# A change to a kernel

A Trainium2 kernel in raw Bass. Each change is traced through the code before it is run; then its result is given, and at the end why.

## The inputs

From the reference program:

~~~python
D_MODEL = 1024
BATCH = 1
SEQ = 512
DEPTH = 2
HEAD_DIM = 64
NSA_HEADS = 8
NSA_KV_GROUPS = 1
NSA_HPG = NSA_HEADS // NSA_KV_GROUPS
SB_HEADS = 4
SB_HEAD_DIM = 128
ROPE_THETA = 500000.0
ROT_DIM = HEAD_DIM // 4
CMP_BLOCK = 32
CMP_STRIDE = 16
CMP_HIDDEN = 256
SEL_BLOCK = 64
SEL_TOP_N = 8
WINDOW = 512
Q_BLOCK = 128
D_FF = 4 * D_MODEL
RMS_EPS = 1e-6
NSA_W = NSA_HEADS * HEAD_DIM
KV_W = NSA_KV_GROUPS * HEAD_DIM
SB_W = SB_HEADS * SB_HEAD_DIM
IN_W = NSA_W + 6 * KV_W + 3 * NSA_HEADS + 3 * SB_W + 2 * D_MODEL
GRID_W = 64
CTX_LEN = 256
N_MIXERS = 2
D_FF_2 = 4 * D_MODEL
N_MOD = 6
NORM_EPS = 1e-6
MLA_HEADS = 8
MLA_NOPE = 128
MLA_ROPE = 64
MLA_V = 128
MLA_Q_RANK = 384
MLA_KV_RANK = 256
ROPE_BASE = 10000.0
GLA_HEADS = 4
GLA_DK = D_MODEL // 2 // GLA_HEADS
GLA_DV = D_MODEL // GLA_HEADS
GLA_GATE_RANK = 16
GLA_TAU = 16.0
GLA_CHUNK = 64
_drawn_inputs = setup_inputs
def setup_inputs(seed=0):
    out = dict(first_inputs(seed))
    for name, value in second_inputs(seed + 1).items():
        if name != "x":
            out[name + "_2"] = value
    return out
def setup_inputs(seed=0):
    import zlib
    import numpy as np
    out = dict(_drawn_inputs(seed))
    spreads = {}
    factors = {'ctx_2': 2.671,
     'norm_g_2': 5.792,
     'mla_g_q_2': 8.0,
     'mla_g_kv_2': 8.0,
     'gla_b_gate_2': 6.349,
     'gla_g_o_2': 8.0}
    for name, (base, spread) in spreads.items():
        noise = np.random.default_rng([zlib.crc32(name.encode()), seed]).standard_normal(out[name].shape)
        drawn = base * np.exp(spread * noise) if base else spread * noise
        out[name] = jnp.asarray(drawn.astype(out[name].dtype))
    for name, factor in factors.items():
        out[name] = (out[name] * factor).astype(out[name].dtype)
    return out
~~~

## The kernel

This version passes the check below. Parts that the changes do not touch are left out, as marked.

~~~python
from contextlib import ExitStack, contextmanager
import numpy as np
import concourse.bass as bass
from concourse import mybir
F32 = mybir.dt.float32
F32R = mybir.dt.float32r
I32 = mybir.dt.int32
U32 = mybir.dt.uint32
ALU = mybir.AluOpType
ACT = mybir.ActivationFunctionType
AX_X = mybir.AxisListType.X
P = 128
D = 1024
KT = D // P
SEQ = 512
CTX = 256
TOK = SEQ + CTX
DEPTH = 2
UNIT = 2048
# ... lines 20 to 26 left out
NCP = 32
QT = SEQ // P
UNITS_QKV = 10
UNITS_CMP = 4
UNITS_MERGE = 12
UNITS_OUT = 4
FF_GROUPS = 8
UNITS_FF = 4 * FF_GROUPS
UNITS_1 = UNITS_QKV + UNITS_MERGE + UNITS_OUT + UNITS_FF
ADA_TURNS = 6 * DEPTH
# ... lines 37 to 43 stand in the diff
          "rope_perm", "axial_perm", "gla_f", "gla_b", "eps"]
def const_table():
    r = np.arange(P)
    t = {}
    t["ident"] = np.eye(P)
# ... lines 49 to 75 left out
    return np.concatenate([t[n] for n in CONSTS], 1).astype(np.float32)
# ... lines 77 to 90 left out
def load_unit(sp, k, n, src, width=UNIT, it=0, per=0):
    if n >= 2:
        sp.wait_ge(k.w_hi, n - 1 + per * it)
        sp.wait_ge(k.w_lo, n - 1 + per * it)
    sp.dma_start(k.raw[:, n % 2, 0:width], src).then_inc(k.w_loaded[n % 2], 16)
def split_hi(act, k, n, used=None, width=UNIT, it=0, per=0):
    act.wait_ge(k.w_loaded[n % 2], 16 * (n // 2 + 1) + 8 * per * it)
    if used is not None:
        act.wait_ge(*used)
    act.activation(k.whi[:, n % 2, 0:width], k.raw[:, n % 2, 0:width], ACT.Copy).then_inc(k.w_hi, 1)
def split_lo(dve, k, n, width=UNIT, it=0, per=0):
    dve.wait_ge(k.w_hi, n + 1 + per * it)
    dve.tensor_tensor(k.wlo[:, n % 2, 0:width], k.raw[:, n % 2, 0:width],
                      k.whi[:, n % 2, 0:width].bitcast(F32), ALU.subtract).then_inc(k.w_lo, 1)
def unit_ready(pe, k, n, it=0, per=0):
    pe.wait_ge(k.w_lo, n + 1 + per * it)
def mm3(pe, outs, whi, wlo, xs, start, stop):
    for c, (out, (xhi, xlo)) in enumerate(zip(outs, xs)):
        pe.matmul(out, whi, xhi, start=start, stop=False)
        pe.matmul(out, whi, xlo, start=False, stop=False)
    for out, (xhi, xlo) in zip(outs, xs):
        last = pe.matmul(out, wlo, xhi, start=False, stop=stop)
    return last
def chunks(t):
    return [(0, 512)] if t == 512 else [(0, 512), (512, 256)]
def tile_out(k, slot, tok):
    base = slot * 512 * len(chunks(tok))
    return base, [k.ps[:, base + c0:base + c0 + w] for c0, w in chunks(tok)]
def dense_tile(pe, k, outs, w_tiles, x_hi, x_lo, tok, x_wait=None):
    for i, (whi, wlo) in enumerate(w_tiles):
# ... lines 121 to 123 left out
        last = mm3(pe, outs, whi, wlo, xs, i == 0, i == len(w_tiles) - 1)
# ... lines 125 to 131 left out
class Norm:
    NAMES = ("squared", "summed", "root", "column", "inverse", "diag", "spread")
    def __init__(self, k, name, src, kt, tok, bank, it=0, sems=None):
        self.k, self.src, self.kt, self.tok, self.bank, self.it = k, src, kt, tok, bank, it
        self.nt = tok // P
        self.name = name
        self.sems = sems or [k.sem(f"{name}_{s}") for s in self.NAMES]
        self.squared, self.summed, self.root, self.column, self.inverse, self.diag, self.spread = self.sems
        self.sums = self.rb = k.ps[:, bank * 512:bank * 512 + tok]
        self.stat = k.ps[:, 3584:3584 + self.nt]
    def at(self, it):
        return Norm(self.k, self.name, self.src, self.kt, self.tok, self.bank, it, self.sems)
# ... lines 144 to 149 left out
    def act_all(self, act, before=None):
# ... lines 151 to 188 left out
class Normed:
    def __init__(self, k, name, norm, hi, lo, parts):
        self.k, self.norm, self.hi, self.lo, self.parts = k, norm, hi, lo, parts
        self.scaled, self.hi_done, self.lo_done = [k.sem(f"{name}_{s}") for s in ("scaled", "hi_done", "lo_done")]
    def dve(self, dve):
# ... lines 194 to 196 left out
        def lo(t):
            dve.wait_ge(self.hi_done, np_ * (t + 1))
            for c0, w, scale, shift in self.parts:
                src = k.sqt[:, t % 2, c0:c0 + w]
# ... lines 201 to 254 left out
def first_tiles(pe, k, n, cols, count, tok, x_wait, ready):
    outs = [tile_out(k, j, tok)[1] for j in range(count)]
# ... lines 257 to 264 left out
def stage_qkv(nc, k, b, stream, first_unit):
    norm = Norm(k, "n1", k.x, KT, SEQ, 5)
    normed = Normed(k, "h1", norm, k.hhi, k.hlo, [(0, SEQ, b.g[:, 0, :], None)])
    ready, taken = k.sem("qkv_ready"), k.sem("qkv_taken")
    ring, tiles = 4, 2 * UNITS_QKV - 4 + 2 * QT
    n0 = first_unit
    with nc.Block() as block:
        @block.sync
        def _(sp):
            for n in range(n0, n0 + UNITS_QKV + 2):
                load_unit(sp, k, n, stream(n))
        @block.tensor
        def _(pe):
# ... lines 278 to 281 left out
            for u in range(1, UNITS_QKV):
                n = n0 + u
                unit_ready(pe, k, n)
                if u < UNITS_QKV - 2:
                    for m in range(2):
                        if j >= ring:
                            pe.wait_ge(taken, j - ring + 1)
                        _, outs = tile_out(k, j % ring, SEQ)
# ... lines 290 to 303 left out
        def _(dve):
            split_first(dve, k, n0)
            norm.dve_all(dve)
            normed.dve(dve)
            for u in range(2, UNITS_QKV):
                split_lo(dve, k, n0 + u)
# ... lines 310 to 346 left out
def stage_rope(nc, k, b):
    turned, half1, half2, rotated = k.sem("rope_turned"), k.sem("rope_cos"), k.sem("rope_sin"), k.sem("rope_done")
# ... lines 349 to 354 left out
        def _(sp):
            for u in range(2):
                sp.dma_start(b.cw[:, u, :], b.cw_src[u]).then_inc(b.cw_loaded[u], 16)
            for c in range(2):
                for r in range(2 if c == 0 else 1):
                    sp.dma_start(b.w2[:, c, :, 64 * r:64 * r + 64],
                                 b.w2_src[c].rearrange("(h p) n -> p h n", p=P)).then_inc(b.small_loaded, 16)
                sp.dma_start(b.pe[:, c, :], b.pe_src[c]).then_inc(b.small_loaded, 16)
            for u in range(2, 4):
                sp.dma_start(b.cw[:, u, :], b.cw_src[u]).then_inc(b.cw_loaded[u], 16)
        @block.tensor
        def _(pe):
            for i, src in enumerate(srcs):
                pe.matmul(k.ps[:, i * 512:(i + 1) * 512], k.c["rope_perm"], src, start=True, stop=True).then_inc(turned, 1)
            for t in range(QT):
                pe.transpose(k.ps[:, 3072 + t * P:3072 + (t + 1) * P], b.vv[:, t * P:(t + 1) * P], k.c["ident"]).then_inc(flipped, 1)
            pe.wait_ge(gated, 1)
            for t in range(QT):
                pe.transpose(k.ps[:, 3584 + t * 24:3584 + (t + 1) * 24], b.gate_t[0:24, t * P:(t + 1) * P],
                             k.c["ident"][0:24, 0:24]).then_inc(flipped, 1)
        @block.gpsimd
        def _(pool):
            for i, src in enumerate(srcs):
                if i >= 2:
                    pool.wait_ge(rotated, i - 1)
                pool.tensor_tensor(k.sqt[:, i % 2, 0:SEQ], src, b.cos, ALU.mult).then_inc(half1, 1)
        @block.vector
        def _(dve):
            for i, dst in enumerate(dsts):
                dve.wait_ge(turned, i + 1)
                if i:
                    dve.wait_ge(rotated, i)
                dve.tensor_tensor(k.acc[:, 0:SEQ], k.ps[:, i * 512:(i + 1) * 512], b.sin, ALU.mult).then_inc(half2, 1)
                dve.wait_ge(half2, i + 1)
                dve.wait_ge(half1, i + 1)
                dve.tensor_tensor(dst, k.acc[:, 0:SEQ], k.sqt[:, i % 2, 0:SEQ], ALU.add).then_inc(rotated, 1)
        @block.scalar
        def _(act):
            act.activation(b.gate_t[0:24, :], b.gate_t[0:24, :], ACT.Sigmoid).then_inc(gated, 1)
            act.wait_ge(flipped, QT)
            act.activation(b.v[:, :, :].rearrange("p a b -> p (a b)"), k.ps[:, 3072:3584], ACT.Copy)
            act.wait_ge(flipped, 2 * QT)
            act.activation(b.gate[:, :, :].rearrange("p a b -> p (a b)"), k.ps[:, 3584:3584 + 96], ACT.Copy)
def stage_compress(nc, k, b):
    added, hidden, gelu, turned, copied, outs_ready = (
        k.sem(f"cmp_{s}") for s in ("pe_added", "hidden", "gelu", "turned", "copied", "out"))
    half = CMP_T // 4
    with nc.Block() as block:
        @block.vector
        def _(dve):
            dve.wait_ge(b.small_loaded, 80)
            for c in range(2):
                view = b.kv_cmp[:, c, :].rearrange("p (c r) -> p r c", r=CMP_S)
                for h in range(2):
                    dve.tensor_tensor(b.blk[:, c, h * half:(h + 1) * half, 0:NC],
                                      view[:, 0:CMP_S:2, h:h + NC],
                                      b.pe[:, c, h * half:(h + 1) * half].unsqueeze(2).to_broadcast([P, half, NC]),
                                      ALU.add).then_inc(added, 1)
# ... lines 413 to 442 left out
        def _(act):
# ... lines 444 to 446 left out
            for c in range(2):
                act.wait_ge(turned, c + 1)
                src = k.ps[:, 1024 + 512 * c:1024 + 512 * c + 2 * NCP].rearrange("p (h c) -> p h c", c=NCP)
# ... lines 450 to 454 left out
def stage_cmp_attention(nc, k, b):
    scored, masked, expd, probs, flipped, chain = (
        k.sem(f"ca_{s}") for s in ("scored", "masked", "exp", "probs", "flipped", "chain"))
# ... lines 458 to 516 left out
def stage_causal_attention(nc, k, b, ada):
# ... lines 518 to 520 left out
    U = 2 * QT
# ... lines 522 to 525 left out
    with nc.Block() as block:
# ... lines 527 to 608 left out
        def _(dve):
            with dve.Fori(0, HEADS // 2) as it:
# ... lines 611 to 616 left out
                def top(u):
# ... lines 618 to 622 left out
                    diag = both[:, :, t * P:w]
# ... lines 624 to 785 left out
def stage_merge(nc, k, b, stream, n0):
    names = ("ready", "taken_a", "taken_v", "gates", "part", "mixed", "hi_done", "lo_done")
    s = {n: k.sem(f"mg_{n}") for n in names}
    TURNS, PAIRS = 2, 2
    per = UNITS_MERGE // TURNS
    with nc.Block() as block:
        @block.sync
        def _(sp):
            with sp.Fori(0, TURNS) as it:
                for u in range(per):
                    load_unit(sp, k, n0 + u + 2, stream(n0 + u + 2 + per * it), it=it, per=per)
        @block.tensor
        def _(pe):
            with pe.Fori(0, TURNS) as it:
                for pr in range(PAIRS):
                    for u in range(3):
                        n = n0 + 3 * pr + u
                        unit_ready(pe, k, n, it, per)
                        for g in range(2 if u == 2 else 1):
                            for m in range(2):
# ... lines 806 to 811 left out
                                _, outs = tile_out(k, slot, SEQ)
# ... lines 813 to 821 left out
        def _(act):
            split_hi(act, k, n0)
            split_hi(act, k, n0 + 1)
            def turn(it, last_turn):
                for pr in range(PAIRS):
                    base = PAIRS * it + pr
# ... lines 828 to 847 left out
        def _(dve):
            split_lo(dve, k, n0)
            split_lo(dve, k, n0 + 1)
            def turn(it, last_turn):
                for pr in range(PAIRS):
                    base = PAIRS * it + pr
# ... lines 854 to 875 left out
                            dve.sem_inc(s["taken_v"], 2)
# ... lines 877 to 882 left out
def stage_project(nc, k, name, stream, n0, xhi, xlo, y, tok, last_unit):
    ready, taken = k.sem(f"{name}_ready"), k.sem(f"{name}_taken")
    ring = 4
    with nc.Block() as block:
        @block.sync
        def _(sp):
            for n in range(n0 + 2, min(n0 + 4 + 2, last_unit)):
                load_unit(sp, k, n, stream(n))
        @block.tensor
        def _(pe):
            for j in range(KT):
                if j % 2 == 0:
                    unit_ready(pe, k, n0 + j // 2)
                if j >= ring:
                    pe.wait_ge(taken, j - ring + 1)
                _, outs = tile_out(k, j % ring, tok)
                last = dense_tile(pe, k, outs, unit_tiles(k, n0 + j // 2, 0, KT, 256, j % 2), xhi, xlo, tok)
                last.then_inc(ready, 1)
        @block.vector
        def _(dve):
            for u in range(4):
                split_lo(dve, k, n0 + u)
        @block.scalar
        def _(act):
            split_hi(act, k, n0)
            split_hi(act, k, n0 + 1)
            for j in range(KT):
                act.wait_ge(ready, j + 1)
                base, _ = tile_out(k, j % ring, tok)
                act.activation(y[:, j, 0:tok], k.ps[:, base:base + tok], ACT.Copy).then_inc(taken, 1)
                if j % 2 and j // 2 + 2 < 4:
                    split_hi(act, k, n0 + j // 2 + 2, (ready, j + 1))
    return n0 + 4
def stage_mlp(nc, k, name, stream, n0, y, hid_hi, hid_lo, tok, post, pre, last_unit):
# ... lines 917 to 922 left out
    ring = 4
    T1, T2 = 4, KT
    last_u = n0 + UNITS_FF
    with nc.Block() as block:
        @block.sync
        def _(sp):
            with sp.Fori(0, FF_GROUPS - 1) as it:
                for u in range(4):
                    load_unit(sp, k, n0 + u + 2, stream(n0 + u + 2 + 4 * it), it=it, per=4)
            for n in range(last_u - 2, min(last_u + 2, last_unit)):
                load_unit(sp, k, n, stream(n))
        @block.gpsimd
        def _(pool):
            res.pool(pool)
        @block.tensor
        def _(pe):
# ... lines 939 to 941 left out
            first_tiles(pe, k, n0, 256, 2, tok, lambda i: normed.pe_wait(pe, i), s["ready"])
            def group(it, first):
                for j in range(2 if first else 0, T1 + T2):
# ... lines 945 to 955 left out
                    _, outs = tile_out(k, j % ring, tok)
# ... lines 957 to 966 left out
        def _(act):
# ... lines 968 to 970 left out
            def group(it, last_group):
# ... lines 972 to 974 left out
                for j in range(T1):
                    act.wait_ge(s["ready"], (T1 + T2) * it + j + 1)
                    base, _ = tile_out(k, j % ring, tok)
# ... lines 978 to 990 left out
        def _(dve):
# ... lines 992 to 996 left out
            def group(it, first, last_group):
# ... lines 998 to 1006 left out
                for j in range(T2):
                    dve.wait_ge(s["ready"], (T1 + T2) * it + T1 + j + 1)
                    base, _ = tile_out(k, (T1 + j) % ring, tok)
                    src = k.ps[:, base:base + tok]
                    if first:
                        dve.tensor_copy(y[:, j, 0:tok], src).then_inc(s["added"], 1)
                    else:
                        dve.tensor_tensor(y[:, j, 0:tok], src, y[:, j, 0:tok], ALU.add).then_inc(s["added"], 1)
# ... lines 1015 to 1026 left out
        def _(pe):
            norm.pe_all(pe)
        @block.scalar
        def _(act):
            norm.act_all(act)
        @block.vector
        def _(dve):
            norm.dve_all(dve)
            res.dve(dve)
        @block.gpsimd
        def _(pool):
            res.pool(pool)
def stage_rope_tables(nc, k, b, positions, inv_freq):
    loaded, chain, sined = k.sem("rt_loaded"), k.sem("rt_chain"), k.sem("rt_sin")
# ... lines 1041 to 1044 left out
    with nc.Block() as block:
        @block.sync
        def _(sp):
            sp.dma_start(b.pos_i, positions.partition_broadcast(P)).then_inc(loaded, 16)
            sp.dma_start(b.inv, inv_freq).then_inc(loaded, 16)
        @block.vector
        def _(dve):
# ... lines 1052 to 1061 left out
            for i, (dst, shift) in enumerate(((b.sin, 0.0), (b.cos, float(np.pi / 2)))):
# ... lines 1063 to 1070 left out
            dve.sem_inc(sined, 1)
        @block.scalar
        def _(act):
            act.wait_ge(sined, 1)
            act.activation(b.sin, b.sin, ACT.Sin)
# ... lines 1076 to 1082 stand in the diff
    with nc.Block() as block:
        @block.sync
        def _(sp):
            for dst, src in ((b.ada_b, a["ada_b"]), (b.g, a["norm_g2"]), (b.axial, a["axial"]), (b.g_q, a["g_q"]),
                             (b.g_kv, a["g_kv"]), (b.g_o, a["g_o"])):
                sp.dma_start(dst, src).then_inc(loaded, 16)
            load_unit(sp, k, 0, stream(0))
            load_unit(sp, k, 1, stream(1))
        @block.vector
        def _(dve):
# ... lines 1093 to 1096 left out
            for l in range(DEPTH):
                for j, (m, plus) in enumerate(((1, 1.0), (2, 0.0), (4, 1.0), (5, 0.0))):
# ... lines 1099 to 1109 left out
def stage_norm_dense(nc, k, name, stream, n0, n_units, width, cols, out, tok, parts):
    norm = Norm(k, f"{name}_n", k.x, KT, tok, 5)
    normed = Normed(k, f"{name}_h", norm, k.hhi, k.hlo, parts)
    ready, taken = k.sem(f"{name}_ready"), k.sem(f"{name}_taken")
    ring, per = 4, cols // P
    with nc.Block() as block:
        @block.sync
        def _(sp):
            for n in range(n0 + 2, n0 + n_units + 2):
                load_unit(sp, k, n, stream(n))
        @block.tensor
        def _(pe):
            norm.pe_all(pe)
            unit_ready(pe, k, n0)
            first_tiles(pe, k, n0, cols, per, tok, lambda i: normed.pe_wait(pe, i), ready)
            for j in range(per, n_units * per):
                if j % per == 0:
                    unit_ready(pe, k, n0 + j // per)
                if j >= ring:
                    pe.wait_ge(taken, j - ring + 1)
                _, outs = tile_out(k, j % ring, tok)
                last = dense_tile(pe, k, outs, unit_tiles(k, n0 + j // per, 0, KT, cols, j % per), k.hhi, k.hlo, tok)
                last.then_inc(ready, 1)
        @block.vector
        def _(dve):
            split_first(dve, k, n0, min(n_units, 2), width)
            norm.dve_all(dve)
            normed.dve(dve)
            for u in range(2, n_units):
                split_lo(dve, k, n0 + u, width)
        @block.scalar
        def _(act):
            norm.act_all(act)
            normed.act(act)
            for j in range(n_units * per):
                act.wait_ge(ready, j + 1)
                base, _ = tile_out(k, j % ring, tok)
                act.activation(out[:, j, 0:tok], k.ps[:, base:base + tok], ACT.Copy).then_inc(taken, 1)
                if j % per == per - 1 and j // per + 2 < n_units:
                    split_hi(act, k, n0 + j // per + 2, (ready, j + 1), width)
    return n0 + n_units
def stage_norm(nc, k, name, src, kt, hi, lo, scale):
    norm = Norm(k, f"{name}_n", src, kt, TOK, 5)
    normed = Normed(k, f"{name}_h", norm, hi, lo, [(0, TOK, scale, None)])
    with nc.Block() as block:
        @block.tensor
        def _(pe):
            norm.pe_all(pe)
        @block.vector
        def _(dve):
            norm.dve_all(dve)
            normed.dve(dve)
        @block.scalar
# ... lines 1163 to 1194 stand in the diff
        return [(0, 512), (512, w - 512)] if w > 512 else [(0, w)]
    with nc.Block() as block:
        @block.sync
        def _(sp):
            with sp.Fori(0, MH // 2) as it:
                for hd in range(2):
                    load_unit(sp, k, n0 + hd + 2, stream(n0 + hd + 2 + 2 * it), it=it, per=2)
        def head(pe, hd, H, it):
            n = n0 + hd
            tiles = lambda off, kt: [(k.whi[:, n % 2, off + i * P:off + (i + 1) * P], k.wlo[:, n % 2, off + i * P:off + (i + 1) * P])
                                     for i in range(kt)]
            unit_ready(pe, k, n, it, 2)
            pe.wait_ge(s["expd"], U * H)
            dense_tile(pe, k, tile_out(k, 0, TOK)[1], tiles(W_QN, 3), b.cq_hi, b.cq_lo, TOK).then_inc(s["projected"], 1)
            dense_tile(pe, k, tile_out(k, 1, TOK)[1], tiles(W_QR, 3), b.cq_hi, b.cq_lo, TOK).then_inc(s["projected"], 1)
# ... lines 1210 to 1222 stand in the diff
                k0, w = keys(u)
                c = slice(u * P, (u + 1) * P)
                if u == 0:
                    pe.wait_ge(s["taken_a"], 3 * H + 3)
                    pe.wait_ge(s["rotated"], H + 1)
                else:
                    pe.wait_ge(s["expd"], U * H + max(u - 1, 0))
                base = (u % 2) * 1024
                for p0, pw in pieces(w):
                    out = k.ps[:, base + p0:base + p0 + pw]
                    pe.matmul(out, b.qn[:, c], b.kn[:, k0 + p0:k0 + p0 + pw], start=True, stop=False)
                    last = pe.matmul(out, b.qr[0:64, c], b.krope[0:64, k0 + p0:k0 + p0 + pw], start=False, stop=True)
                last.then_inc(s["scored"], 1)
# ... lines 1236 to 1239 left out
                pe.wait_ge(s["copied_v"], QT * H + min(u, QT))
                for j in range(w // P):
                    last = pe.transpose(k.ps[:, 2048 + j * P:2048 + (j + 1) * P], b.p[:, u % 2, j * P:(j + 1) * P], k.c["ident"])
                last.then_inc(s["flipped"], 1)
# ... lines 1244 to 1254 stand in the diff
            scores(1)
            flips(0)
            for u in range(U):
                if u + 2 < U:
# ... lines 1259 to 1263 left out
        def _(pe):
            with pe.Fori(0, MH // 2) as it:
                for hd in range(2):
                    head(pe, hd, 2 * it + hd, it)
        @block.gpsimd
        def _(pool):
            with pool.Fori(0, MH) as H:
                pool.wait_ge(s["raw"], H + 1)
                pool.tensor_tensor(b.qcos, b.qraw, b.axial[:, 0, :], ALU.mult).then_inc(s["half1"], 1)
        def head_v(dve, hd, H, it, last_head):
            n = 0
            def link(ins):
                nonlocal n
# ... lines 1277 to 1284 stand in the diff
            dve.wait_ge(s["half2"], H + 1)
            dve.tensor_tensor(b.qr[:, 0:SEQ], k.acc[:, 0:SEQ], b.qcos, ALU.add).then_inc(s["rotated"], 1)
            if not last_head:
                split_lo(dve, k, n0 + hd + 1, MLA_U, it=it, per=2)
            def top(u):
                _, w = keys(u)
                dve.wait_ge(s["scored"], U * H + u + 1)
                base = (u % 2) * 1024
                link(dve.tensor_reduce(b.st[:, u % 2, 0:1], k.ps[:, base:base + w], AX_X, ALU.max))
                dve.tensor_scalar(b.st[:, u % 2, 1:2], b.st[:, u % 2, 0:1], -MLA_SCALE, None, ALU.mult).then_inc(s["maxed"], 1)
# ... lines 1295 to 1300 left out
            def copy(u):
                if u < QT:
                    dve.wait_ge(s["flipped"], U * H + u + 1)
                    if u >= 2:
                        dve.wait_ge(s["summed"], U * H + u - 1)
                    dve.tensor_copy(b.pt[:, u % 2, 512:TOK], k.ps[:, 2560:2560 + TOK - 512]).then_inc(s["copied_v"], 1)
# ... lines 1307 to 1316 left out
            dve.tensor_tensor(k.hlo[:, H, :], k.ps[:, 3072:3072 + TOK], k.hhi[:, H, :].bitcast(F32),
                              ALU.subtract).then_inc(s["lo_done"], 1)
            assert n == LINKS
        @block.vector
        def _(dve):
            split_lo(dve, k, n0, MLA_U)
            with dve.Fori(0, MH // 2 - 1) as it:
                for hd in range(2):
                    head_v(dve, hd, 2 * it + hd, it, False)
# ... lines 1326 to 1341 stand in the diff
                if u >= 2:
                    act.wait_ge(s["flipped"], U * H + u - 1)
                base = (u % 2) * 1024
                act.activation(b.p[:, u % 2, 0:w], k.ps[:, base:base + w], ACT.Exp, bias=b.st[:, u % 2, 1:2],
                               scale=MLA_SCALE, accum_out=b.st[:, u % 2, 2:3]).then_inc(s["expd"], 1)
            def copy(u):
# ... lines 1348 to 1350 left out
                if u >= 2:
                    act.wait_ge(s["summed"], U * H + u - 1)
                act.activation(b.pt[:, u % 2, 0:w], k.ps[:, 2048:2048 + w], ACT.Copy).then_inc(s["copied_a"], 1)
# ... lines 1354 to 1359 left out
            act.wait_ge(s["summed"], U * (H + 1))
            act.activation(k.hhi[:, H, :], k.ps[:, 3072:3072 + TOK], ACT.Copy).then_inc(s["hi_done"], 1)
        @block.scalar
        def _(act):
            split_hi(act, k, n0, width=MLA_U)
            with act.Fori(0, MH // 2 - 1) as it:
                for hd in range(2):
                    head_a(act, hd, 2 * it + hd, it, False)
            for hd in range(2):
                head_a(act, hd, MH - 2 + hd, MH // 2 - 1, hd == 1)
    return n0 + MH
def stage_gla_heads(nc, k, b, a, stream, n0):
# ... lines 1372 to 1375 left out
    s = {n: k.sem(f"gla_{n}") for n in names}
# ... lines 1377 to 1389 left out
    PS_A, PS_S, PS_O, PS_T = (0, 1024), (512, 1536), (2048, 2560), (2048, 3072)
    BIG = 3e38
    with nc.Block() as block:
        @block.sync
        def _(sp):
            with sp.Fori(0, GH) as it:
                sp.wait_ge(s["biased"], 2 * it)
                sp.dma_start(b.w2s, a["gla_w2"][it]).then_inc(s["small"], 16)
                sp.dma_start(b.bias, a["gla_b"][it]).then_inc(s["small"], 16)
                for u in range(4):
                    load_unit(sp, k, n0 + u + 2, stream(n0 + u + 2 + 4 * it), it=it, per=4)
        @block.tensor
        def _(pe):
            with pe.Fori(0, GH) as it:
# ... lines 1404 to 1406 left out
                dense_tile(pe, k, [k.ps[:, 0:512]], unit_tiles(k, n0, 0, KT, P, 0), k.hhi, k.hlo, SEQ).then_inc(s["projected"], 1)
                dense_tile(pe, k, tile_out(k, 1, TOK)[1], unit_tiles(k, n0, 1024, KT, P, 0), k.hhi, k.hlo, TOK).then_inc(s["projected"], 1)
                pe.wait_ge(s["small"], 32 * (it + 1))
                pe.wait_ge(s["lo_done"], 2 * it)
# ... lines 1411 to 1416 left out
                for t in range(6):
# ... lines 1418 to 1426 left out
                    if t % 2:
                        last.then_inc(s["projected"], 1)
                unit_ready(pe, k, n0 + 2, it, 4)
                for m in range(2):
                    if m == 1:
                        pe.wait_ge(s["taken_v"], 3 * it + 1)
                    dense_tile(pe, k, [k.ps[:, R_AT[m]:R_AT[m] + 512]], unit_tiles(k, n0 + 2, 0, KT, 256, m),
                               k.hhi, k.hlo, SEQ).then_inc(s["projected"], 1)
                pe.wait_ge(s["tilted"], 4 * it + 4)
                pe.wait_ge(s["taken_v"], 3 * it + 3)
# ... lines 1437 to 1488 left out
        def _(pool):
            pool.memset(b.y, 0.0).then_inc(s["zeroed"], 1)
            with pool.Fori(0, GH) as it:
                for d in range(2):
                    pool.wait_ge(s["decays"], 2 * it + d + 1)
                    pool.wait_ge(s["taken_k"], it + 1)
                    pool.tensor_tensor(tail[d], tail[d], b.k, ALU.mult).then_inc(s["tilted_p"], 1)
        def turn_v(dve, it, last_turn):
# ... lines 1497 to 1527 left out
            for d, mask in enumerate((k.c["gla_f"], k.c["gla_b"])):
                dve.wait_ge(s["attended"], 2 * it + d + 1)
                link(dve.tensor_scalar(att[d], k.ps[:, PS_A[d]:PS_A[d] + SEQ], BIG, -BIG, ALU.min, ALU.max))
                tiles = att[d].rearrange("p (t q) -> p t q", q=P)
# ... lines 1532 to 1534 left out
            for i in range(STEPS):
                for d in range(2):
# ... lines 1537 to 1539 left out
                    src = k.ps[:, PS_S[d]:PS_S[d] + 256]
# ... lines 1541 to 1553 left out
            for t in range(2):
                dve.wait_ge(s["hi_done"], 2 * it + t + 1)
                dve.tensor_tensor(b.o_lo[:, t, :], b.of[:, t, :], b.o_hi[:, t, :].bitcast(F32),
                                  ALU.subtract).then_inc(s["lo_done"], 1)
# ... lines 1558 to 1560 left out
            for m in range(KT):
                dve.wait_ge(s["ready"], KT * it + m + 1)
# ... lines 1563 to 1568 left out
        def _(dve):
            split_lo(dve, k, n0)
            split_lo(dve, k, n0 + 1)
            with dve.Fori(0, GH - 1) as it:
                turn_v(dve, it, False)
            turn_v(dve, GH - 1, True)
        def v_pair(act, pair, P0):
            a = V_AT[2 * pair]
            act.wait_ge(s["projected"], P0 + 3 + pair)
            act.activation(b.v[:, 2 * pair:2 * pair + 2, :].rearrange("p a b -> p (a b)"), k.ps[:, a:a + 512],
                           ACT.Copy).then_inc(s["taken_v"], 1)
        def turn_a(act, it, last_turn):
            norm = b.o_norm.at(it)
            P0 = TILES * it
            act.wait_ge(s["projected"], P0 + 1)
            act.activation(b.q, k.ps[:, 0:512], ACT.Copy, scale=float(P ** -0.5)).then_inc(s["taken_q"], 1)
            act.wait_ge(s["projected"], P0 + 2)
            act.activation(b.k, k.ps[:, 1024:1024 + TOK], ACT.Copy).then_inc(s["taken_k"], 1)
# ... lines 1587 to 1597 left out
            for d in range(2):
# ... lines 1599 to 1601 left out
                src = cum[0][:, 0:SEQ] if d == 0 else b.kt[:, 1, :]
                act.activation(b.qt[:, d, :], src, ACT.Exp, scale=inv_tau)
                act.activation(tail[d], tail[d], ACT.Exp, scale=inv_tau)
                act.activation(b.kt[:, d, :], src, ACT.Exp, scale=-inv_tau).then_inc(s["decays"], 1)
# ... lines 1606 to 1608 left out
            for m in range(2):
                act.wait_ge(s["projected"], P0 + 6 + m)
                act.activation(b.sr[:, m, :], k.ps[:, R_AT[m]:R_AT[m] + 512], ACT.Silu).then_inc(s["taken_r"], 1)
            for d in range(2):
                act.wait_ge(s["flipped"], 2 * it + d + 1)
                act.activation(b.ket[:, d, :, :].rearrange("p a b -> p (a b)"), k.ps[:, PS_T[d]:PS_T[d] + TOK],
                               ACT.Copy).then_inc(s["turned"], 1)
            if not last_turn:
                split_hi(act, k, n0 + 4, (s["projected"], P0 + 7), it=it, per=4)
            act.wait_ge(s["summed"], it + 1)
            act.activation(b.of[:, 0, :], k.ps[:, PS_O[0]:PS_O[0] + 512], ACT.Copy).then_inc(s["o_out"], 1)
            act.activation(b.of[:, 1, :], k.ps[:, PS_O[1]:PS_O[1] + 512], ACT.Copy).then_inc(s["o_out"], 1)
            norm.act_all(act, lambda e, t: e.wait_ge(s["o_out"], 2 * it + t + 1))
            for t in range(2):
                act.wait_ge(s["value"], 2 * it + t + 1)
                act.activation(b.o_hi[:, t, :], b.of[:, t, :], ACT.Copy).then_inc(s["hi_done"], 1)
# ... lines 1625 to 1627 left out
        def _(act):
            split_hi(act, k, n0)
            split_hi(act, k, n0 + 1)
            with act.Fori(0, GH - 1) as it:
                turn_a(act, it, False)
            turn_a(act, GH - 1, True)
    return n0 + U_GLA * GH
def second_block(nc, k, a):
    at = k.at
    b = Bag()
    stream = lambda n: a["stream2"][n]
# ... lines 1639 to 1642 left out
    b.g_q, b.g_kv, b.g_o = at("g_q", [P, 3], F32, 113.25), at("g_kv", [P, 2], F32, 113.3125), at("g_o", [P, 2], F32, 113.375)
    b.st, b.spare = at("mla_stat", [P, 2, 4], F32, 113.5), at("spare", [P, 1], F32, 113.5625)
    b.ada_b, b.g = at("ada_b", [P, ADA_TURNS, KT], F32, 117), at("norm_g2", [P, DEPTH, 4, KT], F32, 118)
    y = at("y2", [P, KT, TOK], F32, 151)
    down = at("mla_down", [P, 6, TOK], F32, 151)
# ... lines 1648 to 1656 stand in the diff
    n = 0
    with k.sem_scope():
# ... lines 1659 to 1666 stand in the diff
        stage_residual(nc, k, "mlp0r", y, TOK, parts_of(b, 0, 3, TOK))
    c = Bag()
    c.g_o = b.g_o
    low = at("gate_low", [P, 1, TOK], F32, 114)
    c.lr = low[:, 0, :]
# ... lines 1672 to 1678 left out
    n = stage_norm_dense(nc, k, "gate1", stream, n, U_GATE, 1024, P, low, TOK,
                         parts_of(b, 1, 0, TOK, 0))
    c.o_norm = Norm(k, "o_norm", c.of, 2, SEQ, 6)
    r_set = k.sem("reset_set")
    with nc.Block() as block:
        @block.vector
        def _(dve):
            dve.memset(c.reset, 1.0).then_inc(r_set, 1)
            dve.wait_ge(r_set, 1)
            dve.memset(c.reset.rearrange("p (c i) -> p c i", i=CH)[:, :, 0:1], 0.0)
    n = stage_gla_heads(nc, k, c, a, stream, n)
    hid_hi, hid_lo = at("hid_hi3", [P, 4, SEQ], F32R, 114), at("hid_lo3", [P, 4, SEQ], F32R, 122)
    n = stage_mlp(nc, k, "mlp1", stream, n, c.y, hid_hi, hid_lo, SEQ, parts_of(b, 1, 1, SEQ), parts_of(b, 1, 2, SEQ, 3), UNITS_2)
    stage_residual(nc, k, "mlp1r", c.y, SEQ, parts_of(b, 1, 3, SEQ))
    assert n == UNITS_2
def second_arrays(g, a):
# ... lines 1695 to 1698 left out
    a["norm_g2"] = np.ascontiguousarray(g["norm_g_2"].reshape(DEPTH, 4, KT, P).transpose(3, 0, 1, 2))
    a["g_q"], a["g_kv"], a["g_o"] = col(g["mla_g_q_2"][0]), col(g["mla_g_kv_2"][0]), col(g["gla_g_o_2"][0])
    a["ada_w"] = np.stack([units(g["ada_w_2"][l], KT, 256, U_ADA) for l in range(DEPTH)])
    out = []
# ... lines 1703 to 1712 stand in the diff
    w1 = g["gla_w_gate1_2"][0]
    z = np.zeros((D, 16), w1.dtype)
    gate = units(np.concatenate([w1[0], z, w1[1], z], 1), KT, P, 1)
    out.append(np.concatenate([gate, np.zeros_like(gate)], 2))
    wq, wk, wv, wr, wo = (g[f"gla_w_{c}_2"][0] for c in "qkvro")
    for h in range(GH):
        out.append(np.concatenate([units(w[:, P * h:P * (h + 1)], KT, P, 1) for w in (wq, wk)], 2))
        out.append(units(wv[:, 256 * h:256 * (h + 1)], KT, 256, 1))
        out.append(units(wr[:, 256 * h:256 * (h + 1)], KT, 256, 1))
        out.append(units(wo[256 * h:256 * (h + 1)], 2, 1024, 1))
    out.append(mlp_units(g["mlp_w1_2"][1], g["mlp_w2_2"][1]))
    a["stream2"] = np.concatenate(out)
    assert a["stream2"].shape == (UNITS_2, P, UNIT)
    w2 = g["gla_w_gate2_2"][0]
    low = np.zeros((GH, 64, P), w2.dtype)
# ... lines 1728 to 1731 left out
def rings(k, sec, kb):
    k.whi = k.at(f"w_hi_{sec}", [P, 2, UNIT], F32R, kb)
    k.wlo = k.at(f"w_lo_{sec}", [P, 2, UNIT], F32R, kb + 16)
def first_block(nc, k, a):
    at = k.at
# ... lines 1737 to 1745 left out
    b.qr, b.kr = at("qr", [P, 4, SEQ], F32, 141), at("kr", [P, 2, SEQ], F32, 149)
# ... lines 1747 to 1756 left out
    b.p, b.pt = at("p", [P, 2, 2, SEQ], F32, 175), at("pt", [P, 2, 2, SEQ], F32, 183)
# ... lines 1758 to 1760 left out
    b.sp, b.tot, b.a = at("sp", [P, QT, SEQ], F32, 121), at("tot", [P, QT + 1, SEQ], F32, 129), at("sba", [P, QT, SEQ], F32, 139)
    b.kst, b.vst = at("kst", [P, SEQ], F32, 147), at("vst", [P, QT, P], F32, 149)
# ... lines 1763 to 1767 left out
    with nc.Fori(0, DEPTH) as layer, k.sem_scope(*k.w_loaded, k.w_hi, k.w_lo):
        stream = lambda n: a["stream1"][layer, n]
        k.layer = layer
        g_loaded = k.sem("g_loaded")
        with nc.Block() as block:
            @block.sync
            def _(sp):
                sp.dma_start(b.g, a["norm_g"][layer]).then_inc(g_loaded, 16)
                sp.wait_ge(g_loaded, 16)
# ... lines 1777 to 1793 left out
def build(nc, a):
    with ExitStack() as es:
        k = Bag()
        k.scope = (es, [])
        def sem(name):
            stack, sems = k.scope
            sems.append(stack.enter_context(nc.semaphore(name)))
            return sems[-1]
# ... lines 1802 to 1809 left out
                    def _(sp):
                        for s in [*k.scope[1], *more]:
                            sp.sem_clear(s)
                k.scope = outer
        k.sem, k.sem_scope = sem, sem_scope
        k.w_loaded = [sem(f"w_loaded{i}") for i in range(2)]
        k.w_hi, k.w_lo = sem("w_hi"), sem("w_lo")
        k.ps = es.enter_context(nc.psum_tensor("ps", [P, 4096], F32))[:]
        origin = -(-nc.sbuf_base // 32) * 32
        def at(name, shape, dt, kb):
            return nc.alloc_sbuf_tensor_at(name, shape, dt, offset=origin + int(kb * 1024))[:]
        k.at = at
# ... lines 1822 to 1824 left out
        k.raw = at("w_raw", [P, 2, UNIT], F32, 31)
        k.sqt, k.acc, k.diag = at("sq", [P, 2, TOK], F32, 47), at("acc", [P, TOK], F32, 53), at("diag", [P, TOK], F32, 56)
# ... lines 1827 to 1832 left out
            def _(sp):
                sp.dma_start(k.x[:, :, 0:SEQ], a["x"]).then_inc(start, 16)
                sp.dma_start(k.x[:, :, SEQ:TOK], a["ctx"]).then_inc(start, 16)
                sp.dma_start(consts, a["consts"]).then_inc(start, 16)
                sp.dma_start(k.cv, a["cvec"]).then_inc(start, 16)
                sp.wait_ge(start, 64)
            @block.scalar
            def _(act):
                act.wait_ge(start, 64)
                act.activation(k.cv, k.cv, ACT.Silu)
# ... lines 1843 to 1849 left out
            def _(sp):
                sp.dma_start(a["out"], k.x[:, :, 0:SEQ]).then_inc(stored, 16)
                sp.wait_ge(stored, 16)
# ... lines 1853 to 1856 left out
def units(w, kt, cols, n):
    w = np.concatenate([w, np.zeros((w.shape[0], n * cols - w.shape[1]), w.dtype)], 1) if w.shape[1] < n * cols else w
    return w.reshape(kt, P, n, cols).transpose(2, 1, 0, 3).reshape(n, P, kt * cols)
# ... lines 1860 to 1905 left out
~~~

## The check

Each version is built for the chip and then run in the instruction-level simulator with its race detector on. The run must end, and the outputs must be finite and agree with the reference within bounds. A version can fail by a data race, a semaphore race, a deadlock, NaN or inf, wrong values, a read of memory that it has not written, or a refusal by the build. The simulator fills memory that was never written with NaN and refuses most reads of bytes that still belong to an earlier tile. The race detector takes semaphore waits and drains, with what follows from them, as order. Queue order serves between TensorE's matmuls and transposes, except in the row-tile case below; on another engine it does not order a compute instruction's write after an earlier compute instruction's read, whatever the distance. It also counts as data races, when nothing orders them, two engines on one PSUM bank and 32-partition quadrant, reads included; two matmuls from different row tiles of one tiling mode into one bank and quadrant; and two Pool instructions in which different Q7 cores both read or both write the same 16 partitions, the cores being counted from each operand's start partition. A wait on an engine's compute instruction covers its earlier compute instructions. Most reads of SBUF or PSUM bytes last written under another tensor's name are refused, padding included.

## Change 1, to the kernel above

~~~diff
--- before.py
+++ after.py
@@ -37,7 +37,7 @@
 U_ADA = 24
 ADA_PER = U_ADA // (HEADS // 2)
 MH = 8
-MLA_U = 1280
+MLA_U = 1024
 GH = 4
 CH = 64
 CONSTS = ["ident", "negtri", "negones", "ones", "sbneg", "sb01", "causal", "cmpneg", "cmpvis",
@@ -1076,7 +1076,7 @@
             act.activation(b.cos, b.cos, ACT.Sin)
 U_DOWN, U_GATE = 3, 1
 U_GLA = 4
-UNITS_2 = U_DOWN + MH + 4 + UNITS_FF + U_GATE + U_GLA * GH + UNITS_FF
+UNITS_2 = U_DOWN + 1 + MH + 4 + UNITS_FF + U_GATE + U_GLA * GH + UNITS_FF
 MLA_SCALE = float(192 ** -0.5)
 def stage_modulation(nc, k, b, a, stream):
     loaded, biased, scales = k.sem("mod_loaded"), k.sem("mod_biased"), k.sem("mod_scales")
@@ -1163,32 +1163,57 @@
         def _(act):
             norm.act_all(act)
             normed.act(act)
-def stage_key_rope(nc, k, b, src):
+def stage_key_rope_values(nc, k, b, src, stream, n0):
     turned, half1, half2 = k.sem("kr_turned"), k.sem("kr_cos"), k.sem("kr_sin")
+    ready, taken = k.sem("values_ready"), k.sem("values_taken")
+    ring, outs = 4, [(t, g) for t in range(TOK // P) for g in range(2)]
     with nc.Block() as block:
+        @block.sync
+        def _(sp):
+            load_unit(sp, k, n0 + 2, stream(n0 + 2))
         @block.tensor
         def _(pe):
             pe.matmul(k.ps[:, 0:SEQ], k.c["axial_perm"], src[:, 0:SEQ], start=True, stop=True).then_inc(turned, 1)
+            unit_ready(pe, k, n0)
+            for j, (t, g) in enumerate(outs):
+                if j >= ring:
+                    pe.wait_ge(taken, j - ring + 1)
+                base = (1 + j % ring) * 512
+                c = slice(t * P, (t + 1) * P)
+                for i in range(2):
+                    a = i * 1024 + g * 512
+                    w = (k.whi[:, n0 % 2, a:a + 512], k.wlo[:, n0 % 2, a:a + 512])
+                    last = mm3(pe, [k.ps[:, base:base + 512]], b.ckv_hi[:, i, c], b.ckv_lo[:, i, c], [w], i == 0, i == 1)
+                last.then_inc(ready, 1)
         @block.gpsimd
         def _(pool):
             pool.tensor_tensor(k.sqt[:, 0, 0:SEQ], src[:, 0:SEQ], b.axial[:, 0, :], ALU.mult).then_inc(half1, 1)
         @block.scalar
         def _(act):
+            split_hi(act, k, n0)
             act.activation(b.krope[:, SEQ:TOK], src[:, SEQ:TOK], ACT.Copy)
+            act.wait_ge(turned, 1)
+            act.wait_ge(half1, 1)
+            for j, (t, g) in enumerate(outs):
+                act.wait_ge(ready, j + 1)
+                base = (1 + j % ring) * 512
+                act.activation(b.v[:, t, g * 512:(g + 1) * 512], k.ps[:, base:base + 512], ACT.Copy).then_inc(taken, 1)
         @block.vector
         def _(dve):
             dve.wait_ge(turned, 1)
             dve.tensor_tensor(k.acc[:, 0:SEQ], k.ps[:, 0:SEQ], b.axial[:, 1, :], ALU.mult).then_inc(half2, 1)
+            split_lo(dve, k, n0)
             dve.wait_ge(half2, 1)
             dve.wait_ge(half1, 1)
             dve.tensor_tensor(b.krope[:, 0:SEQ], k.acc[:, 0:SEQ], k.sqt[:, 0, 0:SEQ], ALU.add)
+    return n0 + 1
 def stage_latent_attention(nc, k, b, stream, n0):
-    names = ("projected", "taken_a", "taken_v", "raw", "turned", "half1", "half2", "rotated", "scored", "maxed",
+    names = ("projected", "taken_a", "staged", "raw", "turned", "half1", "half2", "rotated", "scored", "maxed",
              "expd", "scaled", "flipped", "copied_a", "copied_v", "summed", "hi_done", "lo_done", "chain")
     s = {n: k.sem(f"la_{n}") for n in names}
     U = TOK // P
     LINKS = 2 * U
-    W_QN, W_QR, W_K, W_V = 0, 384, 768, 1024
+    W_QN, W_QR, W_K = 0, 384, 768
     def keys(u):
         return (0, TOK) if u < QT else (SEQ, CTX)
     def pieces(w):
@@ -1210,13 +1235,6 @@
             pe.wait_ge(s["copied_a"], U * H)
             pe.wait_ge(s["copied_v"], QT * H)
             dense_tile(pe, k, tile_out(k, 2, TOK)[1], tiles(W_K, 2), b.ckv_hi, b.ckv_lo, TOK).then_inc(s["projected"], 1)
-            pe.wait_ge(s["lo_done"], H)
-            for t in range(U):
-                c = slice(t * P, (t + 1) * P)
-                for i, w in enumerate(tiles(W_V, 2)):
-                    last = mm3(pe, [k.ps[:, 3072 + t * P:3072 + (t + 1) * P]], b.ckv_hi[:, i, c], b.ckv_lo[:, i, c],
-                               [w], i == 0, i == 1)
-            last.then_inc(s["projected"], 1)
             pe.wait_ge(s["taken_a"], 3 * H + 2)
             pe.matmul(k.ps[:, 1024:1536], k.c["axial_perm"], b.qraw, start=True, stop=True).then_inc(s["turned"], 1)
             def scores(u):
@@ -1244,11 +1262,12 @@
             def values(u):
                 k0, w = keys(u)
                 if u == 0:
-                    pe.wait_ge(s["taken_v"], H + 1)
+                    pe.wait_ge(s["staged"], H + 1)
+                    pe.wait_ge(s["lo_done"], H)
                 pe.wait_ge(s["copied_a"], U * H + u + 1)
                 pe.wait_ge(s["copied_v"], QT * H + min(u + 1, QT))
                 for j in range(w // P):
-                    last = pe.matmul(k.ps[:, 3072 + u * P:3072 + (u + 1) * P], b.v[:, k0 // P + j, :],
+                    last = pe.matmul(k.ps[:, 3072 + u * P:3072 + (u + 1) * P], b.vst[:, k0 // P + j, :],
                                      b.pt[:, u % 2, j * P:(j + 1) * P], start=j == 0, stop=j == w // P - 1)
                 last.then_inc(s["summed"], 1)
             scores(0)
@@ -1277,8 +1296,8 @@
                 n += 1
                 ins.then_inc(s["chain"], 1)
                 dve.wait_ge(s["chain"], LINKS * H + n)
-            dve.wait_ge(s["projected"], 4 * H + 4)
-            dve.tensor_copy(b.v[:, :, :].rearrange("p a b -> p (a b)"), k.ps[:, 3072:3072 + TOK]).then_inc(s["taken_v"], 1)
+            dve.wait_ge(s["summed"], U * H)
+            dve.tensor_copy(b.vst, b.v[:, :, bass.ds(H * P, P)]).then_inc(s["staged"], 1)
             dve.wait_ge(s["turned"], H + 1)
             dve.tensor_tensor(k.acc[:, 0:SEQ], k.ps[:, 1024:1536], b.axial[:, 1, :], ALU.mult).then_inc(s["half2"], 1)
             dve.wait_ge(s["half1"], H + 1)
@@ -1326,16 +1345,16 @@
             for hd in range(2):
                 head_v(dve, hd, MH - 2 + hd, MH // 2 - 1, hd == 1)
         def head_a(act, hd, H, it, last_head):
-            act.wait_ge(s["projected"], 4 * H + 1)
+            act.wait_ge(s["projected"], 3 * H + 1)
             act.activation(b.qn, k.ps[:, 0:TOK], ACT.Copy).then_inc(s["taken_a"], 1)
-            act.wait_ge(s["projected"], 4 * H + 2)
+            act.wait_ge(s["projected"], 3 * H + 2)
             act.wait_ge(s["rotated"], H)
             act.activation(b.qraw, k.ps[:, 1024:1536], ACT.Copy).then_inc(s["raw"], 1)
             act.activation(b.qr[:, SEQ:TOK], k.ps[:, 1536:1536 + CTX], ACT.Copy).then_inc(s["taken_a"], 1)
-            act.wait_ge(s["projected"], 4 * H + 3)
+            act.wait_ge(s["projected"], 3 * H + 3)
             act.activation(b.kn, k.ps[:, 2048:2048 + TOK], ACT.Copy).then_inc(s["taken_a"], 1)
             if not last_head:
-                split_hi(act, k, n0 + hd + 1, (s["projected"], 4 * H + 3), MLA_U, it, 2)
+                split_hi(act, k, n0 + hd + 1, (s["projected"], 3 * H + 3), MLA_U, it, 2)
             def exps(u):
                 _, w = keys(u)
                 act.wait_ge(s["maxed"], U * H + u + 1)
@@ -1648,9 +1667,10 @@
     b.cq_hi, b.cq_lo = at("cq_hi", [P, 3, TOK], F32R, 114), at("cq_lo", [P, 3, TOK], F32R, 123)
     b.ckv_hi, b.ckv_lo = at("ckv_hi", [P, 2, TOK], F32R, 132), at("ckv_lo", [P, 2, TOK], F32R, 138)
     b.krope = at("k_rope", [P, TOK], F32, 144)
-    b.qn, b.qr, b.kn = at("q_nope", [P, TOK], F32, 147), at("q_rope", [P, TOK], F32, 150), at("k_nope", [P, TOK], F32, 153)
-    b.v, b.qraw, b.qcos = at("mla_v", [P, TOK // P, P], F32, 156), at("q_raw", [P, SEQ], F32, 159), at("q_cos", [P, SEQ], F32, 161)
-    b.p, b.pt = k.sqt, at("mla_pt", [P, 2, TOK], F32, 163)
+    b.v, b.vst = at("mla_v", [P, TOK // P, MH * P], F32, 147), k.diag.rearrange("p (t n) -> p t n", n=P)
+    b.qn, b.qr, b.kn = at("q_nope", [P, TOK], F32, 171), at("q_rope", [P, TOK], F32, 174), at("k_nope", [P, TOK], F32, 177)
+    b.qraw, b.qcos = at("q_raw", [P, SEQ], F32, 180), at("q_cos", [P, SEQ], F32, 182)
+    b.p, b.pt = k.sqt, at("mla_pt", [P, 2, TOK], F32, 184)
     hid_hi, hid_lo = at("hid_hi2", [P, 4, TOK], F32R, 127), at("hid_lo2", [P, 4, TOK], F32R, 139)
     rings(k, "second", 175)
     stage_modulation(nc, k, b, a, stream)
@@ -1659,8 +1679,10 @@
         n = stage_norm_dense(nc, k, "down", stream, n, U_DOWN, UNIT, 256, down, TOK, parts_of(b, 0, 0, TOK, 0))
         stage_norm(nc, k, "cq", down[:, 0:3, :], 3, b.cq_hi, b.cq_lo, b.g_q)
         stage_norm(nc, k, "ckv", down[:, 3:5, :], 2, b.ckv_hi, b.ckv_lo, b.g_kv)
-        stage_key_rope(nc, k, b, down[:, 5, :])
+        n = stage_key_rope_values(nc, k, b, down[:, 5, :], stream, n)
+        k.whi, k.wlo = at("w_hi_mla", [P, 2, MLA_U], F32R, 191), at("w_lo_mla", [P, 2, MLA_U], F32R, 199)
         n = stage_latent_attention(nc, k, b, stream, n)
+        rings(k, "rest", 175)
         n = stage_project(nc, k, "mla_o", stream, n, k.hhi, k.hlo, y, TOK, UNITS_2)
     with k.sem_scope():
         n = stage_mlp(nc, k, "mlp0", stream, n, y, hid_hi, hid_lo, TOK, parts_of(b, 0, 1, TOK), parts_of(b, 0, 2, TOK, 3), UNITS_2)
@@ -1703,10 +1725,11 @@
     dkv = g["mla_w_dkv_2"][0]
     out.append(units(np.concatenate([g["mla_w_dq_2"][0], dkv, dkv[:, 256:]], 1), KT, 256, U_DOWN))
     uq, ukv = g["mla_w_uq_2"][0], g["mla_w_ukv_2"][0]
+    out.append(units(np.concatenate([ukv[:, 256 * h + P:256 * (h + 1)] for h in range(MH)], 1), 2, 1024, 1))
     for h in range(MH):
         q, kv = uq[:, 192 * h:192 * (h + 1)], ukv[:, 256 * h:256 * (h + 1)]
         row = np.concatenate([units(q[:, :P], 3, P, 1), units(np.concatenate([q[:, P:], q[:, P:]], 1), 3, P, 1),
-                              units(kv[:, :P], 2, P, 1), units(kv[:, P:], 2, P, 1)], 2)
+                              units(kv[:, :P], 2, P, 1)], 2)
         out.append(np.concatenate([row, np.zeros((1, P, UNIT - MLA_U), row.dtype)], 2))
     out.append(units(g["mla_w_o_2"][0], KT, 256, 4))
     out.append(mlp_units(g["mlp_w1_2"][0], g["mlp_w2_2"][0]))
~~~

### Trace

1. Hunks in order.
 - `MLA_U` goes from 1280 to 1024; `UNITS_2` gains 1.
 - `stage_key_rope` becomes `stage_key_rope_values`. It loads unit `n0 + 2`, splits unit `n0`, and forms all heads' values in PSUM banks 1–4, copied to `b.v`; new semaphores are `values_ready` and `values_taken`.
 - Attention: `taken_v` becomes `staged`, and the per-head V projection and its `lo_done` wait go. `values` reads `b.vst` and waits on `staged` and `lo_done`; DVE copies a head slice of `b.v`; `projected` counts 3 per head.
 - Layout: `mla_v` is 24 KiB at 147, `vst` is `k.diag`, other tensors move, `k.whi`/`k.wlo` are rebound twice.
 - Host arrays: one value unit is added and the V columns leave the head units.

2. Unit numbers. The down stage takes units 0–2 and loads up to 4, so the value stage has n0 = 3. `split_hi` waits `w_loaded[1]` ≥ 16*(3//2+1) = 32, which units 1 and 3 supply. Down splits only units 0–2 (`j // per + 2 < n_units`), so this split brings `w_hi` to 4. `load_unit` for unit 5 waits `w_hi` and `w_lo` ≥ 4, meaning unit 3 has been read from raw slot 1 by both ACT and DVE. Attention starts at 4 with units 4 and 5 loaded, and its loop loads 6–13: n = 6 waits for 5, the split of unit 4. Project starts at 12 and loads 14–17. The parity shift is carried by `n % 2` and `n // 2`.

3. Does the loop formula hold with n0 = 4? For hd 0, n = 5: `16*3 + 16*it`, and real unit 5+2·it needs 16*(3+it). For hd 1, n = 6: 16*4+16·it on slot 0, and unit 6+2·it needs 16*(4+it). Both agree.

4. Value arithmetic. The host unit is `units(..., 2, 1024, 1)`, laid out as kt × 1024, and the kernel indexes `a = i * 1024 + g * 512`. Stationary is `b.ckv_hi[:, i, c]` (128×128), moving is 128×512, output 512 fp32: exactly one bank, as the Trainium skill's PSUM page requires. The result has tokens on partitions and head h in columns h·128. All operands are F32R and in SBUF. `start` is set only on the first matmul of i = 0; mm3 then accumulates five more.

5. PSUM in the value stage. There are 12 outputs, in banks 1,2,3,4,1,… At j = 4 PE waits `taken` ≥ 1, so bank 1 has been read; at j = 11 it waits for 8, the tile j = 7 in bank 4. DVE reads bank 0, which the loop never writes.

6. Does `b.v` overwrite `down` while it is read? `down` covers 151–169 and `src` is 166–169; `mla_v` covers 147–171. PE and Pool read `src[:, 0:SEQ]`; ACT waits `turned` and `half1` before its first `b.v` write. ACT itself reads `src[:, SEQ:TOK]` at 168–169 for `krope`, and writes those bytes at j = 10 (t = 5, g = 0, 167–169). Queue order alone would not order that write after the read. At j = 4, however, PE waits `taken` ≥ 1, an ACT increment later than the krope copy, and ACT waits `ready` ≥ 5; the chain therefore reaches j = 10. Tiles j < 4 touch 147–155 only.

7. Progress in that stage. ACT splits first, DVE needs only `turned` and then `w_hi`, PE then sees `w_lo` = 4. No cycle.

8. Layout during attention: `b.v` 147–171, `qn` 171–174, `qr` 174–177, `kn` 177–180, `qraw` 180–182, `qcos` 182–184, `pt` 184–190, `w_hi_mla` 191–199, `w_lo_mla` 199–207. The end equals the old rings' 175+32 = 207, so space does not grow. `krope` ends at 147. `qr`, `kn` and others lie on the old ring, last used one block earlier.

9. Names. `w_hi_mla` is written by `split_hi(act, k, n0, width=MLA_U)` in the attention stage before PE reads it; width 1024 = 384+384+256 covers every tile. After the rebinding to `rest`, project splits units 12 and 13 itself before PE reads. `mla_v` is fully written (6 × 1024 columns). `vst` is a view of `diag`, the same tensor, and all 768 columns are rewritten per head. `y2` at 151 is rewritten by project before use.

10. Staging. DVE waits `summed` ≥ 6H, so PE's reads of the former `vst` are finished; PE's `values(0)` waits `staged` ≥ H+1. H = 0 passes at once, H = 1 waits 6, H = 7 waits 42. The copy's shapes are both [128, 6, 128]. A register column offset is legal insofar as `k.hhi[:, H, :]` is already addressed that way by DVE.

11. Removed waits. The old `lo_done` wait guarded banks 6–7 before V was projected there. Now the first write to 3072 is in `values`, behind `lo_done` ≥ H, the last reader in the head; ACT's read precedes it, since `hlo` subtracts `hhi`, whose bytes that ACT copy writes (the `hi_done` wait itself falls in lines left out). ACT's copy comes from complete sums (`summed` ≥ U*(H+1)). DVE's lost `projected` wait also kept `k.acc` from being overwritten early: its previous reader incremented `rotated`, PE waited `rotated` in `scores`, and `summed` ≥ 6H and `turned` follow that. Covered.

12. Does another PE write now run too early? Projections need `expd` ≥ 6H (banks 0–3) and `copied_a`, `copied_v` (banks 4–5); DVE's max precedes `expd` through `maxed`. `turned` overwrites bank 2 only after `taken_a` ≥ 3H+2. `scores(1)` in bank 2 follows `rotated` ≥ H+1 taken at u = 0, so DVE's read of the rotation is finished.

13. Count of `projected`: three increments per head, and ACT waits 3H+1, +2, +3. At H = 7 the last wait is 24 = 3·8. `split_hi` after 3H+3 overwrites the slot of head H−1, whose matmuls are earlier on PE; the `wlo` slot follows through `w_hi`. The attention stage's own semaphores stay single-producer.

14. Could PE running ahead deadlock? PE at head H cannot pass `values(0)` before DVE's `lo_done` for H−1, which needs ACT's copy after `summed` = 6H, already given. DVE then stages, waits `turned`, which PE issues before `values`. It closes without a cycle.

15. Host count: 3+1+8+4+32+1+16+32 = 97 matches `UNITS_2`, and each head row is 1024 plus 1024 zeros.

16. No fault was found. The riskiest access is the `b.v` write over `down`, closed by `act.wait_ge(turned, 1)`, `act.wait_ge(half1, 1)` and the `taken`/`ready` ring. What remains is in lines left out and in `bass.ds` with a register offset. The forecast is a pass.

Verdict before the run: it passes the check (chance of passing: 87 in 100).

### Result

The version passed the check.

## Why change 1 passed

A near version failed with a data race:

~~~text
RaceCondition: Single-core race (core 0)
WRITE(mla_v_4882) without proper synchronization with prior op READ(mla_down_4876) which is Pool instruction #61, but this WRITE is only synchronized with Pool instructions through #60.
Prior Instruction I-5675 :  PL TensorTensor out=[dt.float32@sq_52_set:[[1536, 128], [1, 512]]] in=[dt.float32@mla_down_4876_set+3840:[[4608, 128], [1, 512]], dt.float32@axial_4866_set:[[1024, 128], [1, 512]]] op=AluOpType.mult  update:S[kr_cos]++1
[cut]
~~~

From that version to this one:

~~~diff
--- before.py
+++ after.py
@@ -1193,4 +1193,6 @@
             split_hi(act, k, n0)
             act.activation(b.krope[:, SEQ:TOK], src[:, SEQ:TOK], ACT.Copy)
+            act.wait_ge(turned, 1)
+            act.wait_ge(half1, 1)
             for j, (t, g) in enumerate(outs):
                 act.wait_ge(ready, j + 1)
~~~

The new `mla_v` tensor lies at 147 to 171 KiB, over `mla_down` at 151, whose last plane `src` is still read in the same block: by PE (`turned`), by Pool (`half1`) and by ACT for `krope`. The place most easily broken is ACT's copy into `b.v`, since `ready` orders it only after PE's matmuls and what PE had waited for (`w_lo` and `taken`), and none of that follows Pool's read. The lines that keep it right are `act.wait_ge(turned, 1)` and `act.wait_ge(half1, 1)` before the loop.

The near version lacks exactly these two lines. Its message names a WRITE of `mla_v_4882` against the READ of `mla_down_4876` by Pool instruction #61, the `TensorTensor` that updates `kr_cos`, which is `half1`; the write was ordered with Pool only through #60. The operand offset +3840 is plane 5 of 768 elements, so `src`. The rule, from the message and the check: a write over bytes that another engine reads needs a semaphore path from that read.

The `turned` wait is probably redundant, because PE's `ready` increments come after its rotation matmul and a wait covers earlier instructions of that engine; not run apart.

The trace in hindsight. The forecast was right. Step 6 decided it: it found the overlap of `mla_v` with `down` and closed Pool's read with the `half1` wait, the very line the near version lacks. Its ACT self-overlap also recounts: `src` starts at 166 KiB, `src[:, SEQ:TOK]` is 168 to 169, and the t = 5, g = 0 tile is 167 to 169, reached through `taken` and `ready`. Step 15's sum 3+1+8+4+32+1+16+32 is 97. Step 11 rested partly on the left-out `hi_done` wait, and step 16 left `bass.ds` with a register offset open; the pass settles both for the simulator, not for the chip.

To carry over. When a change places a new tensor over one that the same block still reads, list every engine that reads the old bytes and find, for each, a semaphore path (or, for the writing engine's own reads, an explicit drain) before the first write over them; a wait on the compute instruction that produces the new data covers only that engine's earlier compute instructions and what that engine had waited for, with what follows from those waits.
